# A change to a kernel

A Trainium2 kernel in raw Bass. Each change is traced through the code before it is run; then its result is given, and at the end why.

## The inputs

From the reference program:

~~~python
D_MODEL = 1024
BATCH = 1
SEQ = 512
DEPTH = 2
CHUNK = 64
LEFT_CHUNKS = 8
BAND_CHUNKS = LEFT_CHUNKS + 1
N_HEADS = 16
HEAD_DIM = D_MODEL // N_HEADS
REL_CLIP = 128
LRU_WIDTH = ((4 * D_MODEL // 3 + 127) // 128) * 128
N_LRU_BLOCKS = 16
LRU_BLOCK = LRU_WIDTH // N_LRU_BLOCKS
LRU_C = 8.0
CONV_WIDTH = 4
D_FF = 4 * D_MODEL
N_A_LAYERS = DEPTH // 2
N_B_LAYERS = DEPTH - N_A_LAYERS
EPS = 1e-6
PLE_DIM = 256
HEAD_DIM_2 = 64
DA_HEADS = 4
DA_V = 2 * HEAD_DIM_2
DA_QK = DA_HEADS * 2 * HEAD_DIM_2
DA_WIDTH = DA_HEADS * DA_V
MLA_HEADS = 8
MLA_NOPE = 64
MLA_ROPE = 32
MLA_V = 64
MLA_Q_RANK = 256
MLA_KV_RANK = 128
MLA_WIDTH = MLA_HEADS * MLA_V
SW_HEADS = 8
SW_KV_HEADS = 2
SW_GROUP = SW_HEADS // SW_KV_HEADS
SW_WINDOW = 128
SW_WIDTH = SW_HEADS * HEAD_DIM_2
N_BRANCHES = 3
REL_BUCKETS = 32
REL_MAX_DIST = 128
BIAS_HEADS = DA_HEADS + SW_HEADS
Q_BLOCK = 128
ROPE_THETA = 10000.0
NEG = -1e30
IN_TOTAL = sum(IN_SIZES)
_drawn_inputs = setup_inputs
def setup_inputs(seed=0):
    out = dict(first_inputs(seed))
    for name, value in second_inputs(seed + 1).items():
        if name != "x":
            out[name + "_2"] = value
    return out
def setup_inputs(seed=0):
    import zlib
    import numpy as np
    out = dict(_drawn_inputs(seed))
    spreads = {}
    factors = {'lru_gate_a_b': 8.0,
     'lru_gate_x_b': 8.0,
     'kv_norm_g': 5.972,
     'kv_ada_b': 7.373,
     'k_norm_g': 8.0,
     'q_norm_g': 8.0,
     'rel_bias': 3.472,
     'rel_bias_2': 2.78,
     'da_lambda_2': 4.979,
     'da_subln_2': 18.399,
     'mla_q_norm_2': 8.0,
     'mla_kv_norm_2': 3.44,
     'sw_sinks_2': 35.405,
     'norm_post_2': 3.658}
    for name, (base, spread) in spreads.items():
        noise = np.random.default_rng([zlib.crc32(name.encode()), seed]).standard_normal(out[name].shape)
        drawn = base * np.exp(spread * noise) if base else spread * noise
        out[name] = __import__('jax').numpy.asarray(drawn.astype(out[name].dtype))
    for name, factor in factors.items():
        out[name] = (out[name] * factor).astype(out[name].dtype)
    return out
~~~

## The kernel

This version passes the check below. Parts that the changes do not touch are left out, as marked.

~~~python
from contextlib import ExitStack, contextmanager
import math
import numpy as np
import concourse.bass as bass
from concourse import mybir
F32 = mybir.dt.float32
F32R = mybir.dt.float32r
I32 = mybir.dt.int32
ALU = mybir.AluOpType
ACT = mybir.ActivationFunctionType
AX = mybir.AxisListType.X
P = 128
T = 512
D = 1024
KD = D // P
NT = T // P
W = 1408
KW = W // P
LRU_BLK = 88
UB = 8
NEG = -1e30
EPS = 1e-6
LRU_C = 8.0
HD = 64
MLA_QK = 96
# ... lines 26 to 46 left out
def lru_tiles(j):
    first, last = P * j // LRU_BLK, (P * (j + 1) - 1) // LRU_BLK
    return list(range(LRU_BLK * first // P, (LRU_BLK * (last + 1) - 1) // P + 1))
class Lane:
    def __init__(self, name, eng, sem, plan):
        self.name, self.e, self.sem, self.plan = name, eng, sem, plan
        self.total, self.local, self.in_loop, self.i = 0, 0, None, None
    @contextmanager
    def loop(self, n):
        self.in_loop, self.local = f"{self.name}{self.total}_{self.plan['n']}", 0
        self.plan["n"] += 1
        with self.e.Fori(0, n) as i:
            self.i = i
            yield i
        self.plan["per_iteration"][self.in_loop] = self.local
        self.total += n * self.local
        self.in_loop, self.i, self.local = None, None, 0
    def done(self, ins, ev):
        ins.then_inc(self.sem, 1)
        if self.in_loop is None:
            self.total += 1
        else:
            self.local += 1
        self.plan["events"][ev] = (self.name, self.total + self.local, self.in_loop)
def build(nc, io, plan, counted):
    ctx = ExitStack()
    with ctx:
        def sb(name, shape, dt=F32):
            return ctx.enter_context(nc.sbuf_tensor(name, shape, dt))
        def sem(name):
            return ctx.enter_context(nc.semaphore(name))
        h = sb("h", [P, KD, T])
        xh, xl = sb("xh", [P, KD, T], F32R), sb("xl", [P, KD, T], F32R)
        bh, bl = sb("bh", [P, KW, T], F32R), sb("bl", [P, KW, T], F32R)
        bC, bD, bT = sb("bC", [P, KW, T]), sb("bD", [P, KW, T]), sb("bT", [P, KW, T])
        bS = sb("bS", [P, 4, T])
# ... lines 83 to 85 left out
        bA = sb("bA", [P, 4, T])
        acc = sb("acc", [P, 2, 256])
        vec = sb("vec", [P, NVEC])
        cst = sb("cst", [P, 4, P])
        mod = sb("mod", [P, 112])
        gs = sb("gs", [P, 5, KD])
        sm = sb("sm", [P, 64])
        ps = [ctx.enter_context(nc.psum_tensor(f"ps{b}", [P, T], F32)) for b in range(8)]
        ident, ones, ones64, swap = (cst[:, k, :] for k in range(4))
        SC, SLAM, SBA, SBX, SNM, SRS, SES, SRI, SLN, SSQ = 0, 8, 19, 30, 41, 45, 49, 53, 57, 60
        s_raw = [sem(f"s_raw{p}") for p in range(2)]
        s_hi, s_lo = sem("s_hi"), sem("s_lo")
        s_unit = sem("s_unit")
        s_bank = [sem(f"s_bank{b}") for b in range(4)]
        s_par = sem("s_par")
        s_x = sem("s_x")
        s_a0 = [sem(f"s_a0{k}") for k in range(ADA_FIRST)]
        s_ada = sem("s_ada")
        s_acc = sem("s_acc")
        s_col = sem("s_col")
        s_mod = sem("s_mod")
        s_aux = sem("s_aux")
# ... lines 108 to 113 stand in the diff
        s_exp = sem("s_exp")
        s_w = sem("s_w")
        s_t = sem("s_t")
        s_pt = sem("s_pt")
        s_pv = sem("s_pv")
        s_o = sem("s_o")
        sems = {n: sem(f"lane_{n}") for n in ("pe", "act", "dve", "pool", "sp")}
        block = ctx.enter_context(nc.Block())
        def v(name, k=0, n=1):
            return vec[:, VEC[name] + k:VEC[name] + k + n]
        def vdyn(name, k, n=1):
            return vec[:, bass.ds(VEC[name] + k, n)]
        def program(L):
            pe, act, dve, pool, sp = (L.name == n for n in ("pe", "act", "dve", "pool", "sp"))
            e = L.e
            done = L.done
            U = [0]
            BK = [0, 0, 0, 0]
            NX, NS, NB, NW, AT = [0], [0], [0], [0], [0]
            def need(ev, it=None):
                who, value, in_loop = counted["events"].get(ev, ("dve", 1, None))
                if in_loop is not None:
                    value = value + (L.i if it is None else it) * counted["per_iteration"][in_loop]
                e.wait_ge(sems[who], value)
            def loop(n, *lanes):
                return L.loop(n) if L.name in lanes else _skip()
            def place(u0, it, q):
                return (u0 + q) % 2, (u0 + q) // 2 + it
            def split(u0, it, q):
                p, k = place(u0, it, q)
                if act:
                    e.wait_ge(s_raw[p], 16 * (k + 1))
                    e.wait_ge(s_unit, 2 * k + p - 1)
                    e.activation(wh[p][:], raw[p][:], ACT.Copy).then_inc(s_hi, 1)
                if dve:
                    e.wait_ge(s_hi, 2 * k + p + 1)
                    e.tensor_tensor(wl[p][:], raw[p][:], wh[p][:].bitcast(F32), ALU.subtract)\
                     .then_inc(s_lo, 1)
# ... lines 152 to 155 left out
            def half(u0, it, q, bank, used, part):
                if pe:
                    p, k = place(u0, it, q)
                    if part == 0:
                        e.wait_ge(s_lo, 2 * k + p + 1)
                        e.wait_ge(s_bank[bank], used + 1)
                    for kt in range(KD // 2 * part, KD // 2 * (part + 1)):
                        mm = mm3(ps[bank][:], p, kt, xh[:, kt, :], xl[:, kt, :], kt == 0, kt == KD - 1)
                    if part:
                        mm.then_inc(s_unit, 1)
            def unit_pe(u0, it, q, parts, before=None):
                if not pe:
                    return
                p, k = place(u0, it, q)
                e.wait_ge(s_lo, 2 * k + p + 1)
                for bank, used, blks, tiles, (hi, lo) in parts:
                    e.wait_ge(s_bank[bank], used + 1)
                    for n, (blk, kt) in enumerate(zip(blks, tiles)):
                        if before is not None:
                            before(kt)
                        mm = mm3(ps[bank][:], p, blk, hi[:, kt, :], lo[:, kt, :], n == 0, n == len(blks) - 1)
                mm.then_inc(s_unit, 1)
            def unit_read(u0, it, q):
                e.wait_ge(s_unit, u0 + 2 * it + q + 1)
            FULL = (range(UB), range(KD))
# ... lines 181 to 206 left out
            def ada_load(a):
                e.dma_start(panel, io["ada"][a]).then_inc(s_ada, 16)
# ... lines 209 to 216 left out
            def ada_end(a):
# ... lines 218 to 221 left out
                if dve:
                    e.wait_ge(s_col, a - (ADA_FIRST - 2))
                    if isinstance(a, int):
                        dst, bias = mod[:, 2 * a:2 * a + 2], v("ada_b", 2 * a, 2)
                    else:
                        dst, bias = mod[:, bass.ds(2 * a, 2)], vdyn("ada_b", 2 * a, 2)
                    e.tensor_tensor(dst, ps[6][:, 0:2], bias, ALU.add).then_inc(s_mod, 1)
# ... lines 229 to 266 left out
            def put_all(s, n, make, src, shift, hi, lo):
                for k in range(n + 1):
                    bias = shift(k) if shift and k < n and k % 2 else None
# ... lines 270 to 315 left out
            def last(s, n):
# ... lines 317 to 324 left out
            if sp:
                e.dma_start(vec[:], io["vec"]).then_inc(s_par, 16)
                e.dma_start(cst[:], io["cst"]).then_inc(s_par, 16)
                e.dma_start(h[:], io["x"]).then_inc(s_x, 16)
                for a in range(ADA_FIRST):
                    if a == len(first):
                        for k in range(2):
                            e.dma_start(raw[k][:], io["w"][k]).then_inc(s_raw[k], 16)
                    if a >= len(first):
                        need(f"i{a - len(first)}acc{KD - 1}")
                    e.dma_start(first[a % len(first)], io["ada"][a].rearrange("p a b -> p (a b)")).then_inc(s_a0[a], 16)
# ... lines 336 to 388 left out
            for q in range(2):
                if act:
                    e.wait_ge(s_raw[q], 16)
                    e.activation(wh[q][:], raw[q][:], ACT.Copy).then_inc(s_hi, 1)
                if dve:
                    e.wait_ge(s_hi, q + 1)
                    e.tensor_tensor(wl[q][:], raw[q][:], wh[q][:].bitcast(F32), ALU.subtract).then_inc(s_lo, 1)
            if sp:
                with L.loop(io["units"] // 2 - 1) as i:
                    for p in range(2):
                        e.wait_ge(s_lo, 2 * i + p + 1)
                        e.dma_start(raw[p][:], io["w"][2 * i + (2 + p)]).then_inc(s_raw[p], 16)
# ... lines 401 to 407 left out
            with loop(KW, "pe", "act", "dve", "pool") as it:
# ... lines 409 to 416 left out
                if act:
                    need("Aconv0", it - 1)
                    e.activation(bS[:, 0, :], ps[0][:], ACT.Copy).then_inc(s_bank[0], 1)
# ... lines 420 to 433 left out
                if act:
                    need("Agelu", it - 1)
                    e.activation(bS[:, 1, :], ps[1][:], ACT.Copy).then_inc(s_bank[1], 1)
# ... lines 437 to 471 left out
            for j in range(KW):
# ... lines 473 to 484 left out
                if act:
                    if j >= 2:
                        need(f"G{j - 2}v")
                    e.activation(t1, ps[ba][:], ACT.Tanh, scale=0.5, bias=sm[:, SBA + j:SBA + j + 1]).then_inc(s_bank[ba], 1)
                    e.activation(t2, ps[bx][:], ACT.Tanh, scale=0.5, bias=sm[:, SBX + j:SBX + j + 1]).then_inc(s_bank[bx], 1)
# ... lines 490 to 528 left out
            used = [BK[0], BK[1]]
            if dve:
                ada_stands(ADA_FIRST + KW)
            for j in range(KW):
                if pe:
                    p, k = place(u0, 0, j)
                    e.wait_ge(s_lo, 2 * k + p + 1)
                    for blk in range(UB):
                        m, kt = divmod(UB * j + blk, KW)
# ... lines 538 to 540 left out
                        if kt == 0:
                            e.wait_ge(s_bank[bk], used[bk] + m // 2 + 1)
# ... lines 543 to 547 left out
                for blk in range(UB):
                    m, kt = divmod(UB * j + blk, KW)
# ... lines 550 to 571 left out
            def mlp(s, g2, ada0):
                u0, b = U[0], list(BK)
                with loop(N_FF, "pe", "act", "dve", "pool") as c:
                    it0 = UB * c if not sp else 0
                    for n in range(2 * KD):
# ... lines 577 to 589 left out
                        if up:
                            if act:
                                need(f"{s}y{(n - 2) % KD}", c - (n < 2))
                                e.activation(bS[:, q, :], ps[q][:], ACT.Relu).then_inc(s_bank[q], 1)
# ... lines 594 to 611 left out
            def norm_mod(s, n, src_cols, gain, extra=(), region=bTk, rstd=bT[:, 9, :], fresh=True):
                sh, sc = src_cols
                h_ready()
                mod_gain(s, n, sc, gain)
                norm(s, hk, KD, D, lambda k: gs[:, n, k:k + 1], lambda k: mod[:, sh + k:sh + k + 1], xh, xl,
                     list(extra), region, rstd, fresh)
# ... lines 618 to 621 left out
            o_tok = bD[:, 8, :].rearrange("p (i f) -> p i f", i=NT)
            o_feat, scratch = bD[:, 9, :], bD[:, 10, :]
            def attend(steps, it, before=0, parts=1, fill={}):
                AT[0] += 1
                at = f"at{AT[0]}"
# ... lines 627 to 631 left out
                def scores(n):
                    st = steps[n]
                    for m in range(len(st["q"])):
                        x = xs[n] + m
                        e.wait_ge(s_sread, x0 + (x + 1))
                        e.matmul(ps[2 + x % 2][:, 0:st["nk"]], st["q"][m], st["k"][m], start=True, stop=True)\
                         .then_inc(s_score, 1)
                def maximum(n):
                    st = steps[n]
                    for m in range(len(st["q"])):
                        x = xs[n] + m
                        sc, nm = bD[:, x % 2, 0:st["nk"]], sm[:, SNM + x % 4:SNM + x % 4 + 1]
                        e.wait_ge(s_score, x0 + (x + 2))
                        e.wait_ge(s_exp, x0 + (x + 1))
                        e.scalar_tensor_tensor(sc, ps[2 + x % 2][:, 0:st["nk"]], st["scale"], st["bias"],
                                               ALU.mult, ALU.add).then_inc(s_sread, 1)
                        e.wait_ge(s_sread, x0 + (x + 3))
# ... lines 649 to 699 left out
                def values(n):
                    st = steps[n]
                    e.wait_ge(s_pt, s0 + (n + 3))
                    e.wait_ge(s_o, s0 + (n + 1))
# ... lines 704 to 708 left out
                def results(n):
# ... lines 710 to 713 left out
                    if st.get("lam") is not None:
                        e.wait_ge(s_pv, s0 + (n + 3))
                        e.tensor_copy(st["o"], src).then_inc(s_o, 1)
# ... lines 717 to 725 left out
                    e.tensor_scalar(st["o"], src, ri, None, ALU.mult).then_inc(s_o, 1)
# ... lines 727 to 770 left out
            def copy_out(bank, used, dst):
                if act:
                    e.activation(dst, ps[bank][:], ACT.Copy).then_inc(s_bank[bank], 1)
            def copied(bank, used):
                e.wait_ge(s_bank[bank], used + 2)
            def head_norm(s, bank, used, x, tmp, gain, out, between=lambda: None):
                if act:
                    copied(bank, used)
                    apart()
                    done(e.activation(tmp, x, ACT.Square), s + "hsq")
                between()
                if pe:
                    need(s + "hsq")
                    done(e.matmul(ps[bank][:], ones64, tmp, start=True, stop=True), s + "hsum")
                if act:
                    need(s + "hsum")
                    e.activation(tmp, ps[bank][:], ACT.Sqrt, scale=1.0 / HD, bias=v("eps")).then_inc(s_bank[bank], 1)
                if dve:
                    copied(bank, used + 1)
                    done(e.reciprocal(tmp, tmp), s + "hrs")
                    need(s + "hrs")
                    done(e.scalar_tensor_tensor(out, x, gain, tmp, ALU.mult, ALU.mult), s + "hn")
            def turn_tile(s, bank, used, src, ready):
                if pe:
                    ready()
                    e.wait_ge(s_bank[bank], used + 1)
                    for i in range(NT):
                        mm = e.transpose(ps[bank][:, P * i:P * i + P], src(i), ident)
                    done(mm, s + "tt")
            def by_block(ap):
                return ap.rearrange("p (i f) -> p i f", i=NT)
            if dve:
                ada_stands(N_ADA - 1)
            norm_mod("KV", 2, (96, 104), v("kv_norm_g", 0, 8))
            u0, b = U[0], list(BK)
            with loop(KD // 2, "pe", "act", "dve") as it:
                for q in range(2):
                    unit_pe(u0, it, q, [(q, b[q] + 2 * it, *FULL, (xh, xl))], before=None if q else by_tile("KV"))
                for q in range(2):
                    kt = bC[:, 2 * it + q, :] if L.name in ("pe", "act", "dve") else None
                    if act:
                        unit_read(u0, it, q)
                        need(f"K{q}hn", it - 1)
                        apart()
                    copy_out(q, b[q] + 2 * it, kt)
                    head_norm(f"K{q}", q, b[q] + 2 * it, kt, bS[:, q, :], v("k_g"), kt,
                              lambda: split(u0 + 2, it, q))
# ... lines 818 to 820 left out
            vtok = bT[:, 0:8, :].rearrange("p a b -> p (a b)").rearrange("p (i f) -> p i f", i=NT)
            u0, b = U[0], list(BK)
            with loop(KD // 2, "pe", "act", "dve") as it:
                for q in range(2):
                    unit_pe(u0, it, q, [(q, b[q] + 2 * it, *FULL, (xh, xl))])
                for q in range(2):
                    if act:
                        unit_read(u0, it, q)
                        need(f"V{q}tt", it - 1)
                        if q == 0:
                            need("K1hn", KD // 2 - 1)
                    copy_out(q, b[q] + 2 * it, bS[:, q, :])
                    if act or dve:
                        split(u0 + 2, it, q)
                    turn_tile(f"V{q}", q, b[q] + 2 * it + 1, lambda i: bS[:, q, P * i:P * i + P],
                              lambda: None)
                    if dve:
                        need(f"V{q}tt")
                        if q == 0:
                            stand("KV", KD)
                        e.tensor_copy(vtok[:, :, bass.ds(2 * P * it + P * q, P)], by_block(ps[q][:]))\
                         .then_inc(s_bank[q], 1)
            U[0] += KD
            for q in range(2):
                BK[q] += KD
            bDk = lambda k: bD[:, k, :]
            mod_gain("Q", 3, 56, v("norm1_g", 8, 8))
            norm("Q", hk, KD, D, lambda k: gs[:, 3, k:k + 1], lambda k: mod[:, 48 + k:49 + k], xh, xl, [], bDk,
                 bT[:, 9, :], fresh=False)
            u0, b = U[0], list(BK)
            if act:
                need("V1tt", KD // 2 - 1)
            if act or dve or pe:
                stand("Q", KD)
# ... lines 855 to 914 stand in the diff
                    for q in range(2):
                        unit_pe(u0, it, q, [(q, b[q] + it, *FULL, (bh, bl))])
                        if act:
                            unit_read(u0, it, q)
                        if dve:
                            unit_read(u0, it, q)
                        split(u0 + 2, it, q)
                        if dve:
                            e.scalar_tensor_tensor(h[:, 2 * it + q, :], ps[q][:], mod[:, bass.ds(2 * it + (gcol + q), 1)],
                                                   h[:, 2 * it + q, :], ALU.mult, ALU.add).then_inc(s_bank[q], 1)
                U[0] += KD
# ... lines 926 to 934 stand in the diff
            if act:
                e.wait_ge(s_ada, 16 * (N_ADA - ADA_FIRST + 1))
                e.dma_start(t0.bitcast(I32), io["pos"]).then_inc(s_aux, 16)
            if dve:
                e.wait_ge(s_aux, 16)
                done(e.tensor_copy(sin_t, t0.bitcast(I32)), "R0")
                need("R0")
                invf = vec[R, VEC["inv_freq"]:VEC["inv_freq"] + 1]
                done(e.tensor_scalar(sin_t, sin_t, invf, None, ALU.mult), "R1")
                need("R1")
                done(e.tensor_scalar(t0.bitcast(I32), sin_t, 1 / (2 * math.pi), None, ALU.mult), "R2")
                need("R2")
                done(e.tensor_copy(t1, t0.bitcast(I32)), "R3")
                prev = "R3"
                for n, part in enumerate(TWO_PI):
                    need(prev)
                    done(e.scalar_tensor_tensor(sin_t, t1, -part, sin_t, ALU.mult, ALU.add), f"R4{n}")
                    prev = f"R4{n}"
                need(prev)
                done(e.tensor_scalar(cos_t, sin_t, math.pi / 2, None, ALU.add), "R5")
                need("R5")
                done(e.tensor_scalar(t0, cos_t, PI_IN, 2 * math.pi, ALU.is_gt, ALU.mult), "R6")
                need("R6")
                done(e.tensor_tensor(cos_t, cos_t, t0, ALU.subtract), "R7")
# ... lines 959 to 967 left out
            def rotate(s, bank, used, x, out, tmp):
                if pe:
                    e.wait_ge(s_bank[bank], used + 1)
# ... lines 971 to 978 left out
            def gate_result(s, t, z, th):
                if dve:
# ... lines 981 to 983 left out
                    done(e.scalar_tensor_tensor(o_feat, th, 0.5, o_feat, ALU.mult, ALU.mult), s + "y0")
                put(s, 0, o_feat, bh[:, t, :], bl[:, t, :])
            for l in range(2):
                lam_init = 0.8 - 0.6 * math.exp(-0.3 * l)
                n = f"L{l}"
                h_ready()
                norm(n + "n", hk, KD, D, lambda k: v("pre_g", 8 * l + k), None, xh, xl,
                     [(f"L{l - 1}end",)] if l else [("R9",)], bTk, bT[:, 9, :])
                if dve:
                    dl = v("da_l", 256 * l, 256).rearrange("p (a d) -> p a d", a=4)
                    for m in range(2):
                        done(e.tensor_tensor(scratch[:, HD * m:HD * m + HD], dl[:, 2 * m, :], dl[:, 2 * m + 1, :], ALU.mult), n + "l0")
# ... lines 996 to 1010 left out
                def early_gate(s, u0, m, bank, used, wait=None):
                    def products(part=None):
                        for x in (0, 1) if part is None else (part,):
                            half(u0, 0, m, bank, used, x)
                    def rest():
                        if act:
                            unit_read(u0, 0, m)
                            if wait:
                                wait()
                            e.activation(early[m], ps[bank][:], ACT.Tanh, scale=0.5).then_inc(s_bank[bank], 1)
                        split(u0 + 2, 0, m)
                    return products, rest
                def branch_sum(s, first_branch, stand_event):
# ... lines 1024 to 1026 left out
                    for kind in ("gates4", "sum0", "sum2", "sum4", "gates6", "sum6"):
                        m0 = int(kind[-1])
                        if kind[:-1] == "gates":
                            for m in range(2):
                                unit_pe(u0, 0, n, [(m, b[m] + uses[m], *FULL, (xh, xl))])
                                if act:
# ... lines 1033 to 1035 left out
                                    e.activation(bS[:, m, :], ps[m][:], ACT.Tanh, scale=0.5).then_inc(s_bank[m], 1)
# ... lines 1037 to 1079 left out
                qt, kt, vt, vk, zt, th, zn = (bC[:, k, :] for k in range(7))
                vk = by_block(vk)
                if act:
                    e.dma_start(bC[:, 7:11, :], io["da_bias"]).then_inc(s_bias, 16)
# ... lines 1084 to 1094 left out
                if dve:
                    e.wait_ge(s_bias, 16 * NB[0])
                u0, b = U[0], list(BK)
                def da_head(it, s, prev, units, u0, reg):
# ... lines 1099 to 1103 left out
                    def ready(who):
                        if who == "act":
                            e.wait_ge(s_bank[1], c1 + 1)
                            prev("zz")
                        else:
                            prev("y0")
                    gate_up(s, th, zn, zt, ready)
                    steps = []
                    for i in range(NT):
                        nk = P * (i + 1)
                        steps.append(dict(q=[qt[HD * m:HD * m + HD, P * i:P * i + P] for m in range(2)],
                                          k=[kt[HD * m:HD * m + HD, 0:nk] for m in range(2)], nk=nk, scale=HD ** -0.5,
                                          bias=bC[:, 7 + it, T - nk:T], dv=P, o=o_tok[:, i, :], lam=sm[:, SLN + 2:SLN + 3],
                                          v=[vk[:, m, :] for m in range(i + 1)]))
                    fill = units(it, c0 + 1, c1)
# ... lines 1119 to 1125 left out
                    if act:
                        e.wait_ge(s_o, NS[0] + 4 * reg + (4 + 2))
# ... lines 1128 to 1149 left out
                def next_head(it, c0, c1):
                    s, out = s0, []
                    for q, (bank, used, dst) in enumerate([(0, c0, vt), (1, c1, zn), (0, c0 + 1, qt), (1, c1 + 1, kt)]):
                        def products(q=q, bank=bank, used=used):
                            for part in range(2):
                                half(u0, 2 * it, q, bank, used, part)
                        def rest(q=q, bank=bank, used=used, dst=dst):
                            if act:
                                unit_read(u0, 2 * it, q)
                                if q < 2:
                                    need(s + ("tt0tt", "zz")[q])
                                else:
                                    e.wait_ge(s_score, NX[0] + 8 * it + 9)
                            copy_out(bank, used, dst)
                            split(u0 + 2, 2 * it, q)
# ... lines 1165 to 1207 left out
                if act:
                    need(s + "rk")
                    e.dma_start(bC[:, 10, :], io["mask"]).then_inc(s_bias, 16)
# ... lines 1211 to 1214 left out
                qn, kv, qt = ([bC[:, k + g, :] for g in range(2)] for k in (0, 2, 4))
                zn, th, zt, vk, mask = (bC[:, k, :] for k in range(6, 11))
                vk = by_block(vk)
                qk_hl, kv_hl = (bh[:, 8:10, :], bl[:, 8:10, :]), (bh[:, 10:11, :], bl[:, 10:11, :])
                def low_rank(s, u0, it, g, c0, c1, ready):
                    def products():
                        if pe:
                            if g == 0:
                                p, k = place(u0, it, 0)
                                e.wait_ge(s_lo, 2 * k + p + 1)
                            else:
                                p = place(u0, it, 0)[0]
                            e.wait_ge(s_bank[0], c0 + (g + 1))
                            for m in range(2):
                                mm = mm3(ps[0][:], p, 2 * g + m, qk_hl[0][:, m, :], qk_hl[1][:, m, :], m == 0, m == 1)
                            done(mm, f"{s}q{g}")
                            e.wait_ge(s_bank[1], c1 + (g + 1))
                            mm = mm3(ps[1][:], p, 4 + g, kv_hl[0][:, 0, :], kv_hl[1][:, 0, :], True, True)
                            if g:
                                mm.then_inc(s_unit, 1)
                            else:
                                done(mm, f"{s}k{g}")
                    def rest():
                        if act:
                            need(f"{s}q{g}")
                            ready(g)
                            copy_out(0, c0 + g, qn[g])
                            if g:
                                unit_read(u0, it, 0)
                            else:
                                need(f"{s}k{g}")
                            copy_out(1, c1 + g, kv[g])
                        if g and (act or dve):
                            split(u0 + 2, it, 0)
                    return products, rest
                for g in range(2):
                    products, rest = low_rank(s + "p", u0, 0, g, b[0], b[1], lambda g: (stand(s + "q", 2), stand(s + "k", 1)))
# ... lines 1252 to 1261 left out
                if dve:
                    e.wait_ge(s_bias, 16 * NB[0])
                u0, b = U[0], list(BK)
                s0 = s
                def mla_pair(it, s, prev, units, reg):
# ... lines 1267 to 1270 left out
                    if dve:
                        e.wait_ge(s_score, NX[0] + 8 * reg + 1)
# ... lines 1273 to 1283 left out
                    def ready(who):
                        if who == "act":
                            e.wait_ge(s_bank[0], c0 + 1)
                            prev("zz")
                        else:
                            prev("y0")
                    gate_up(s, th, zn, zt, ready)
                    steps = []
                    for g in range(2):
                        for i in range(NT):
                            nk = P * (i + 1)
                            steps.append(dict(q=[qt[g][0:MLA_QK, P * i:P * i + P]], k=[ks[g][0:MLA_QK, 0:nk]], nk=nk,
                                              scale=MLA_QK ** -0.5, bias=mask[:, T - nk:T], dv=HD,
# ... lines 1297 to 1304 left out
                    if pe:
                        e.wait_ge(s_o, NS[0] + 8 * reg + (8 + 2))
# ... lines 1307 to 1310 left out
                    if dve:
                        need(s + "ot")
                        prev("lo0")
                        e.tensor_copy(o_feat, ps[1][:]).then_inc(s_bank[1], 1)
                        copied(1, c1 + 4)
                    gated(s, it, zt)
                def next_pair(it, c0, c1):
                    s = s0
                    def ready(g):
                        need(f"{s}{g}rc")
                        need(f"{s}t{g}tt")
                    def products(part):
                        return lambda: half(u0, it, 1, 0, c0 + 2, part)
                    def rest():
                        if act:
                            unit_read(u0, it, 1)
                            need(s + "zz")
                        copy_out(0, c0 + 2, zn)
                        split(u0 + 2, it, 1)
                    return {0: low_rank(s, u0, it, 0, c0, c1, ready), 2: low_rank(s, u0, it, 1, c0, c1, ready),
                            4: (products(0), lambda: None), 6: (products(1), rest)}
                def early_gates(ug, c0, c1, last):
                    fill = {}
                    for m in range(4):
                        products, rest = early_gate(s0, ug, m, m % 2, (c0, c1)[m % 2] + m // 2, last if m == 3 else None)
# ... lines 1336 to 1353 left out
                kt, qt, vt, vk, zt, th, zn = (bC[:, k, :] for k in range(7))
                vk = by_block(vk)
                bi = bC[:, 7:11, :].rearrange("p a b -> p (a b)").rearrange("p (h k) -> p h k", h=8)
                if act:
# ... lines 1358 to 1360 left out
                    e.dma_start(bC[:, 7:11, :], io["sw_bias"]).then_inc(s_bias, 16)
# ... lines 1362 to 1378 left out
                if dve:
                    e.wait_ge(s_bias, 16 * NB[0])
                u0, b = U[0], list(BK)
                def sw_pair(it, s, prev, units, reg):
                    c0, c1 = b[0] + it, b[1] + 2 * it
                    def ready(who):
                        if who == "act":
                            e.wait_ge(s_bank[1], c1 + 1)
                            prev("zz")
                        else:
                            prev("y0")
                    gate_up(s, th, zn, zt, ready)
                    steps = []
                    for g in range(2):
                        r = slice(HD * g, HD * g + HD)
                        for i in range(NT):
                            k0 = P * max(i - 1, 0)
                            nk = P * (i + 1) - k0
                            at = 8 * l + 4 * g + it
                            steps.append(dict(q=[qt[r, P * i:P * i + P]], k=[kt[r, k0:k0 + nk]], nk=nk, scale=HD ** -0.5,
                                              bias=bi[:, 4 * g + it, 2 * P - nk:2 * P], dv=HD, o=o_tok[:, i, r],
# ... lines 1400 to 1406 left out
                    fill, tail = units(it, c0, c1)
                    attend(steps, reg, fill=fill)
                    tail()
                    if pe:
                        e.wait_ge(s_o, NS[0] + 8 * reg + (8 + 2))
                    used = c1 + (1 if not isinstance(it, int) else 2)
                    if pe:
                        e.wait_ge(s_bank[1], used + 1)
# ... lines 1415 to 1417 left out
                    if dve:
                        need(s + "ot")
                        prev("lo0")
                        e.tensor_copy(o_feat, ps[1][:]).then_inc(s_bank[1], 1)
                        copied(1, used)
                    gated(s, it, zt)
                def next_window(it, c0, c1):
                    def products(q, bank, used, part):
                        return lambda: half(u0, it, q, bank, used, part)
                    def rest(q, bank, used, dst):
                        def evaluate():
                            if act:
                                unit_read(u0, it, q)
                                if q == 0:
                                    need(s0 + "zz")
                                else:
                                    e.wait_ge(s_score, NX[0] + 8 * it + 9)
                            copy_out(bank, used, dst)
                            split(u0 + 2, it, q)
                        return evaluate
# ... lines 1438 to 1454 left out
                if act:
                    e.wait_ge(s_unit, U[0])
                    e.dma_start(bD[:, 0:2, :], io["ple"][l]).then_inc(s_aux, 16)
# ... lines 1458 to 1465 left out
                with loop(KD // 2, "pe", "act", "dve") as it:
                    for q in range(2):
# ... lines 1468 to 1472 left out
                        if act:
                            e.activation(bC[:, 2 * it + q, :], ps[q][:], ACT.Copy).then_inc(s_bank[q], 1)
# ... lines 1475 to 1498 left out
                for q in range(2):
# ... lines 1500 to 1509 left out
                    if act:
                        for m in range(4):
# ... lines 1512 to 1515 left out
                            e.activation(bT[:, 4 * q + m, :], ps[m][:], ACT.Copy).then_inc(s_bank[m], 1)
# ... lines 1517 to 1527 left out
                with loop(KD // 2, "pe", "act", "dve") as it:
                    for q in range(2):
# ... lines 1530 to 1534 left out
                        if act:
                            need(f"{s}m{q}", it - 1)
                            e.activation(bS[:, q, :], ps[q][:], ACT.Tanh, scale=0.5).then_inc(s_bank[q], 1)
# ... lines 1538 to 1549 left out
            if sp:
                need("L1end")
                e.dma_start(io["out"], h[:]).then_inc(s_out, 16)
                e.wait_ge(s_out, 16)
                for p in range(2):
                    e.wait_ge(s_raw[p], 16 * (io["units"] // 2))
            assert U[0] + 2 == io["units"], U[0]
        for eng, name in ((block.sync, "sp"), (block.tensor, "pe"), (block.scalar, "act"),
                          (block.vector, "dve"), (block.gpsimd, "pool")):
# ... lines 1559 to 1654 left out
def _features(x):
    return np.ascontiguousarray(np.asarray(x).reshape(-1, P).T)
def _vectors(a):
    def rows(x):
        return np.broadcast_to(np.asarray(x).reshape(1, -1), (P, np.asarray(x).size))
    freq = np.zeros((P, 1), np.float32)
    half = (MLA_QK - ROPE0) // 2
    f = (np.float32(10000.0) ** (-np.arange(half, dtype=np.float32) / half)).astype(np.float32)
    freq[ROPE0:MLA_QK, 0] = np.concatenate([f, f])
    two = lambda x: np.concatenate([x, x])
    parts = dict(
        c=_features(a["c"]), ada_b=np.concatenate([_features(a["ada_b"]), _features(a["kv_ada_b"])], 1),
        norm1_g=_features(a["norm1_g"]), norm2_g=_features(a["norm2_g"]), kv_norm_g=_features(a["kv_norm_g"]),
        conv_w=_features(a["lru_conv_w"]), conv_b=_features(a["lru_conv_b"]), ga_b=_features(a["lru_gate_a_b"]),
        gx_b=_features(a["lru_gate_x_b"]), lam=_features(a["lru_lambda"]), k_g=_features(two(a["k_norm_g"])),
        q_g=_features(two(a["q_norm_g"][0])), pre_g=_features(a["norm_pre_2"]), post_g=_features(a["norm_post_2"]),
        mq_g=_features(a["mla_q_norm_2"]), mkv_g=_features(a["mla_kv_norm_2"]), subln=_features(a["da_subln_2"]),
        sinks=rows(a["sw_sinks_2"]), da_l=rows(a["da_lambda_2"]), inv_freq=freq,
        eps=np.full((P, 1), EPS, np.float32))
    return np.ascontiguousarray(np.concatenate([parts[k] for k in VEC], 1))
# ... lines 1675 to 1679 left out
def _biases(a):
    p, j = np.arange(P)[:, None], np.arange(T)[None, :]
    rel = p - (j - (T - P))
    chunk = a["rel_bias"][0][:, np.clip(rel, -128, 128) + 128]
    chunk = np.where((p < 64) & (j >= T - 64), np.float32(NEG), chunk)
    table = a["rel_bias_2"]
    da = np.where(rel < 0, np.float32(NEG), np.moveaxis(table[_bucket(rel)][..., :4], -1, 0))
    mask = np.where(rel < 0, np.float32(NEG), np.float32(0)).astype(np.float32)
    rel = P + p - np.arange(2 * P)[None, :]
    sw = np.where((rel < 0) | (rel >= 128), np.float32(NEG), np.moveaxis(table[_bucket(rel)][..., 4:], -1, 0))
    return [np.ascontiguousarray(x.astype(np.float32)) for x in (chunk, da, mask, sw)]
def kernel(**inputs):
    import concourse.bacc as bacc
    from concourse.bass_utils import run_bass_kernel_spmd
    a = {k: np.asarray(x) for k, x in inputs.items()}
    tiles = lambda x: np.ascontiguousarray(x.T.reshape(-1, P, T).transpose(1, 0, 2))
    stream = _stream(a)
    ada = np.concatenate([a["ada_w"][0], a["ada_w"][1], a["kv_ada_w"], np.zeros((D, 256), np.float32)], 1)
    ada = np.ascontiguousarray(ada.reshape(KD, P, N_ADA + 1, 256).transpose(2, 1, 0, 3))
    cst = np.zeros((P, 4, P), np.float32)
    cst[:, 0] = np.eye(P)
    cst[:, 1] = 1.0
    cst[:HD, 2, :HD] = 1.0
    cst[HD:, 2, HD:] = 1.0
    for m in range(16):
        cst[ROPE0 + 16 + m, 3, ROPE0 + m] = -1.0
        cst[ROPE0 + m, 3, ROPE0 + 16 + m] = 1.0
    chunk, da, mask, sw = _biases(a)
# ... lines 1708 to 1714 stand in the diff
        nc = bacc.Bacc("TRN2", target_bir_lowering=False, num_devices=1)
        io = {k: nc.dram_tensor(f"in_{k}", x.shape, mybir.dt.from_np(x.dtype), kind="ExternalInput").ap()
              for k, x in ins.items()}
        io["out"] = nc.dram_tensor("out", (P, KD, T), F32, kind="ExternalOutput").ap()
        io["units"] = stream.shape[0]
        plan = {"events": {}, "per_iteration": {}, "n": 0}
        build(nc, io, plan, counted)
        counted = plan
    r = run_bass_kernel_spmd(nc, [{f"in_{k}": x for k, x in ins.items()}], core_ids=[0])
    out = r.results[0]["out"]
    return np.ascontiguousarray(out.transpose(1, 0, 2).reshape(D, T).T)[None]
~~~

## The check

Each version is built for the chip and then run in the instruction-level simulator with its race detector on. The run must end, and the outputs must be finite and agree with the reference within bounds. A version can fail by a data race, a semaphore race, a deadlock, NaN or inf, wrong values, a read of memory that it has not written, or a refusal by the build. The simulator fills memory that was never written with NaN and refuses most reads of bytes that still belong to an earlier tile.

## Change 1, to the kernel above

~~~diff
--- before.py
+++ after.py
@@ -108,6 +108,7 @@
         s_bias = sem("s_bias")
         s_out = sem("s_out")
         s_apart = sem("s_apart")
+        s_ready = sem("s_ready")
         s_score = sem("s_score")
         s_sread = sem("s_sread")
         s_nm = sem("s_nm")
@@ -855,60 +856,103 @@
             if pe:
                 e.wait_ge(s_bank[0], b[0] + 1)
                 e.wait_ge(s_bank[1], b[1] + 1)
-            with loop(KD // 2, "pe", "act", "dve", "pool") as it:
-                if act:
-                    e.wait_ge(s_sread, NX[0] + 16 * it + 2)
-                    for n in range(4):
-                        e.dma_start(bS[:, n, :], io["attn_bias"][4 * it + n]).then_inc(s_bias, 16)
-                for u in range(2):
-                    j = 2 * it + u if L.name != "sp" else 0
-                    used = b[u] + 3 * it if L.name != "sp" else 0
-                    qt, kt = bC[:, 8 + u, :], bC[:, 10, :]
-                    unit_pe(u0, it, u, [(u, used, *FULL, (xh, xl))])
+            qts, kts = [bC[:, 8 + u, :] for u in range(2)], [bT[:, 8 + 2 * u, :] for u in range(2)]
+            def bias_load(j, u):
+                e.dma_start(bS[:, 2 * u:2 * u + 2, :], io["attn_bias"][j]).then_inc(s_bias, 16)
+            def prepare(s, it, q, scored):
+                u, j = q % 2, 2 * it + q
+                used = b[u] + 3 * it + 3 * (q // 2)
+                qt, kt = qts[u], kts[u]
+                def first_half():
+                    half(u0, it, q, u, used, 0)
+                def second_half():
+                    half(u0, it, q, u, used, 1)
+                def evict():
                     if act:
-                        unit_read(u0, it, u)
-                    if act or dve:
-                        split(u0 + 2, it, u)
+                        unit_read(u0, it, q)
+                        scored()
+                    copy_out(u, used, qt)
                     if act:
-                        e.wait_ge(s_score, NX[0] + 16 * it + (8 * u + 1))
-                    copy_out(u, used, qt)
-                    head_norm(f"Q{u}", u, used, qt, scratch, v("q_g"), qt)
+                        copied(u, used)
+                        done(e.activation(scratch, qt, ACT.Square), s + "hsq")
+                    split(u0 + 2, it, q)
+                def head_sums():
+                    if pe:
+                        need(s + "hsq")
+                        done(e.matmul(ps[u][:], ones64, scratch, start=True, stop=True), s + "hsum")
+                def finish():
+                    if act:
+                        need(s + "hsum")
+                        e.activation(scratch, ps[u][:], ACT.Sqrt, scale=1.0 / HD, bias=v("eps")).then_inc(s_bank[u], 1)
                     if dve:
-                        e.wait_ge(s_score, NX[0] + 16 * it + (8 * u + 1))
-                        done(e.tensor_copy(kt, bC[:, j, :]), f"Q{u}k")
-                    if pe:
-                        need(f"Q{u}k")
-                    steps = []
-                    for g in range(2):
-                        for i in range(NT):
-                            nk, r = P * (i + 1), slice(HD * g, HD * g + HD)
-                            steps.append(dict(
-                                q=[qt[r, P * i:P * i + P]], k=[kt[r, 0:nk]], nk=nk, scale=HD ** -0.5,
-                                bias=bS[:, 2 * u + g, T - nk:T], dv=HD, o=o_tok[:, i, HD * g:HD * g + HD],
-                                v=[vtok[:, m, bass.ds(P * j + HD * g, HD)] for m in range(i + 1)]))
-                    if dve:
-                        e.wait_ge(s_bias, 64 * it + 64)
-                        need(f"Q{1 - u}tt", it - (u == 0))
-                    attend(steps, it, u, 2)
-                    def ready():
-                        e.wait_ge(s_o, NS[0] + 16 * it + (8 * u + 8 + 2))
-                    turn_tile(f"Q{u}", u, used + 2, lambda i: o_tok[:, i, :], ready)
-                    if act:
-                        need(f"Q{u}tt")
-                        need(f"Q{1 - u}olo", it - (u == 0))
-                        copy_out(u, used + 2, o_feat)
-                        copied(u, used + 2)
+                        copied(u, used + 1)
+                        done(e.reciprocal(scratch, scratch), s + "hrs")
+                        need(s + "hrs")
+                        done(e.scalar_tensor_tensor(qt, qt, v("q_g"), scratch, ALU.mult, ALU.mult), s + "hn")
+                        scored()
+                        e.tensor_copy(kt, bC[:, j, :]).then_inc(s_ready, 1)
+                return (first_half, lambda: None), (second_half, evict), (head_sums, finish)
+            def chunk_pair(s, it, u, prev, fill, more):
+                j = 2 * it + u
+                used = b[u] + 3 * it
+                if act and more:
+                    e.wait_ge(s_sread, NX[0] + 16 * it + (8 * u + 2))
+                    e.wait_ge(s_bias, 16 * j + 16)
+                    bias_load(j + 1, 1 - u)
+                if pe:
+                    e.wait_ge(s_ready, j + 1)
+                steps = []
+                for g in range(2):
+                    for i in range(NT):
+                        nk, r = P * (i + 1), slice(HD * g, HD * g + HD)
+                        at = P * j + HD * g
+                        cols_ = slice(at, at + HD) if isinstance(j, int) else bass.ds(at, HD)
+                        steps.append(dict(
+                            q=[qts[u][r, P * i:P * i + P]], k=[kts[u][r, 0:nk]], nk=nk, scale=HD ** -0.5,
+                            bias=bS[:, 2 * u + g, T - nk:T], dv=HD, o=o_tok[:, i, HD * g:HD * g + HD],
+                            v=[vtok[:, m, cols_] for m in range(i + 1)]))
+                if dve:
+                    e.wait_ge(s_bias, 16 * j + 16)
+                    prev("tt")
+                attend(steps, it, u, 2, fill=fill)
+                def ready():
+                    e.wait_ge(s_o, NS[0] + 16 * it + (8 * u + 8 + 2))
+                turn_tile(s, u, used + 2, lambda i: o_tok[:, i, :], ready)
+                if act:
+                    need(s + "tt")
+                    prev("olo")
+                    copy_out(u, used + 2, o_feat)
+                    copied(u, used + 2)
+                    if L.in_loop:
                         apart()
-                        done(e.activation(bh[:, j, :], o_feat, ACT.Copy), f"Q{u}ohi")
-                    if pool:
-                        need(f"Q{u}ohi")
-                        done(e.tensor_tensor(bl[:, j, :], o_feat, bh[:, j, :].bitcast(F32), ALU.subtract), f"Q{u}olo")
+                    done(e.activation(bh[:, j, :], o_feat, ACT.Copy), s + "ohi")
+                if pool:
+                    need(s + "ohi")
+                    done(e.tensor_tensor(bl[:, j, :], o_feat, bh[:, j, :].bitcast(F32), ALU.subtract), s + "olo")
+            if act:
+                bias_load(0, 0)
+            for products, rest in prepare("Qp", 0, 0, lambda: None):
+                products()
+                rest()
+            def pair_of(it, u, s, prev, last=False):
+                def scored():
+                    e.wait_ge(s_score, NX[0] + 16 * it + (8 * u + 1))
+                fill = {} if last else dict(zip((1, 3, 5), prepare(f"{s}P{u}", it, u + 1, scored)))
+                chunk_pair(f"{s}{u}", it, u, prev, fill, not last)
+            with loop(KD // 2 - 1, "pe", "act", "dve", "pool") as it:
+                if not sp:
+                    pair_of(it, 0, "Q", lambda ev: need("Q1" + ev, it - 1))
+                    pair_of(it, 1, "Q", lambda ev: need("Q0" + ev))
+            if not sp:
+                it = KD // 2 - 1
+                pair_of(it, 0, "Ql", lambda ev: need("Q1" + ev, it - 1))
+                pair_of(it, 1, "Ql", lambda ev: need("Ql0" + ev), last=True)
             U[0] += KD
             for q in range(2):
                 BK[q] += 3 * KD // 2
             NX[0] += 64
             NS[0] += 64
-            NB[0] += 16
+            NB[0] += 8
             def residual(s, gcol):
                 u0, b = U[0], list(BK)
                 with loop(KD // 2, "pe", "act", "dve") as it:
@@ -926,9 +970,9 @@
                 for q in range(2):
                     BK[q] += KD // 2
             if pe:
-                need("Q1olo", KD // 2 - 1)
+                need("Ql1olo")
             residual("AO", 64)
-            norm_mod("M1n", 4, (72, 80), v("norm2_g", 8, 8), [("Q1olo", KD // 2 - 1)])
+            norm_mod("M1n", 4, (72, 80), v("norm2_g", 8, 8), [("Ql1olo",)])
             mlp("M1", 88, None)
             R = slice(ROPE0, MLA_QK)
             cos_t, sin_t, t0, t1 = bA[R, 0, :], bA[R, 1, :], bA[R, 2, :], bA[R, 3, :]
@@ -1708,7 +1752,7 @@
     ins = dict(w=stream, ada=ada, vec=_vectors(a), cst=cst, x=tiles(a["x"][0]),
                ple=np.stack([tiles(a["p_2"][l, 0]) for l in range(2)]),
                pos=np.ascontiguousarray(np.broadcast_to(a["positions_2"].astype(np.int32), (MLA_QK - ROPE0, T))),
-               attn_bias=chunk, mask=mask, da_bias=np.ascontiguousarray(da.transpose(1, 0, 2)),
+               attn_bias=np.ascontiguousarray(chunk.reshape(KD, 2, P, T).transpose(0, 2, 1, 3)), mask=mask, da_bias=np.ascontiguousarray(da.transpose(1, 0, 2)),
                sw_bias=np.ascontiguousarray(sw.transpose(1, 0, 2)).reshape(P, 4, T))
     counted = {"events": {}, "per_iteration": {}}
     for _ in range(2):
~~~

### Trace

1. Hunks in order.
 - Semaphores: `s_ready` is new.
 - Attention block: K copies move from `bC[:, 10]` to `kts` = `bT[:, 8]` and `bT[:, 10]`. Queries stay in `bC[:, 8]` and `bC[:, 9]`. Bias loads become one DMA per head pair into `bS[:, 2u:2u+2]`.
 - Same block: preparation of pair j+1 becomes fills 1, 3, 5 of pair j's `attend`. It uses bank `q % 2`, `scratch` and events `Qp`, `QP0`, `QP1`, `QlP0`.
 - Same block: the loop has 3 trips plus a static tail, and `NB` grows by 8.
 - Residual and M1n waits: `Q1olo` becomes `Ql1olo`.
 - Host: `attn_bias` is regrouped.

2. Bias layout. `chunk` is (16, 128, 512); reshape to (8, 2, 128, 512) and transpose to (8, 128, 2, 512). `io["attn_bias"][j]` is [128, 2, 512], the shape of `bS[:, 2u:2u+2, :]`. Slot 2u+g receives head 2j+g. The old form put head 4it+n in slot n, and `bS[:, 2*u+g]` read head 4it+2u+g = 2j+g. The heads agree.

3. Can a bias load overwrite a slot still being read? `maximum` increments `s_sread` and waits for x0+(x+3), so the credit starts at 2. A pair has 2 x 4 = 8 scores. The load of j+1 into the slots of j-1 waits for NX+8j+2. At j=1 that is NX+10, reached when x=7 of pair 0 is done; at j=6 it is NX+50, reached after x=47. Closed exactly. For `bias_load(0, 0)`, the last visible users of `bS[:, 0]` and `bS[:, 1]` are the V transposes, and act passes `need("V1tt", KD // 2 - 1)` first.

4. Can two DMAs on `s_bias` be confused? Load j+1 is issued after `s_bias >= 16*j+16`, so at most one is outstanding. DVE waits for 16, 32, ..., 128, which are full counts. The total is 8 x 16 = 128, matching `NB[0] += 8`. The Trainium skill's DMA page warns of shared semaphores with two DMAs in flight; that does not arise here.

5. Units and trips. The prologue prepares j=0. Loop it=0 prepares 1 and 2, it=1 prepares 3 and 4, it=2 prepares 5 and 6. The tail prepares 7 and then nothing. That is 8 units, equal to `U[0] += KD`. For q=2, `place` gives parity u0%2 and k = (u0+2)//2+it, the right unit. `split(u0 + 2, it, q)` follows `unit_read` of unit u0+j, so the rewritten `wh`/`wl` half is already consumed.

6. Bank counts. For q=2 on bank 0, `used` = b0+3it+3. The three uses of pair (it,0) are the copy at b0+3it, the Sqrt at +1 and the turned copy at +2. `half` part 0 waits for used+1 = b0+3it+4, which is the count after that last copy. For q=1 on bank 1, `used` = b1+3it and the previous pair's three uses are done. At j=7, `used` = b1+9, matching `chunk_pair` in the tail. The sums matmul waits for `hsq`, which follows the copy out on act. `finish` waits for used+3 before DVE reads. No bank is written under a reader.

7. Can the new query or key overwrite what pair j-1 still reads? `scored` waits for NX+8j+1. `s_score` starts at 1 (`x0 + (x + 2)`), so this means all 8j scores are done. Act waits before the copy to `qt`; DVE waits before the copy to `kt`. Pair j uses the other parity. For j=0 in the prologue, `vtok` holds `bT[:, 0:8]` and rstd is `bT[:, 9]`, so 8 and 10 are apart from both.

8. Does PE see both `qt` and `kt`? `s_ready` is incremented by the `kt` copy only; the write of `qt` by `hn` is the preceding DVE instruction with its own increment. The skill's VectorE page says the next DVE op waits for the pipe to empty and its PSUM page says the queue is strict FIFO, so `s_ready` follows `hn` in completion. DVE reads `qt` and `scratch` in `hn` after `need(s + "hrs")`. The wait j+1 matches one increment per prepare, from 0.

9. `scratch` has one copy. Can act's Square for j+1 overwrite it while `hn` of pair j reads? Act first passes `unit_read` for unit j+1. PE finishes that unit inside `attend` of pair j, after `e.wait_ge(s_ready, j + 1)`, which follows `hn` of pair j. The wait chain closes it. A remaining question is whether `attend` itself touches `bD[:, 10]` or `bT[:, 8]`/`bT[:, 10]`. Its printed part uses `bD[:, x % 2]`, and the output is `bD[:, 8]`; lines 649 to 699 are left out, so this stays unproved.

10. Does an engine wait on its own future? PE at fill 3 completes the second half; act evicts it and signals `hsq`; PE at fill 5 waits for `hsq`. Act's Sqrt waits for `hsum` from fill 5's product, and DVE waits for the Sqrt. Each dependence goes from an earlier fill or from product to rest, the form that `low_rank` uses with its `unit_read`. PE's first half needs bank b+3it+3 free, given by act's `copy_out` of pair j-1, which act reaches before pair j's fills. The dispatch lines of `attend` are left out, but no cycle appears in the printed dependences.

11. Previous-pair waits. At it=0, `need("Q1tt", it - 1)` asks for total+local-per_iteration, at most the count before the loop. In the tail, it-1 = 2 is the last trip of a 3-trip loop. `need("Q0" + ev)` uses the current trip, and `Ql0` is static. DVE waits `prev("tt")` before refilling `o_tok`; act waits `prev("olo")` before refilling `o_feat`. Both names exist.

12. Is the missing `apart()` in `evict` a fault? The body of `apart` is left out. The K loop's uses stand before activations with a loop-indexed operand; in `evict` both `qt` and `scratch` are static. The loop-indexed `bh[:, j, :]` write keeps `apart()` in the loop. RAW from copy to Square is covered by `copied(u, used)` = used+2. No fault is shown.

13. Ends. `Ql1olo` is the last pool event, so the residual sees all of `bh` and `bl`. The ends `NX += 64` and `NS += 64` equal 8 pairs x 8. `vtok` columns use a plain slice for integer j and `bass.ds` otherwise, with the same start P*j+HD*g. The operands are SBUF or PSUM forms already in use on those engines.

14. Weighing: no counter disagrees and every reuse has a wait. The riskiest access is act's Square into the single `scratch` during the previous pair's attention, closed by `unit_read` behind PE's `e.wait_ge(s_ready, j + 1)`. The residual risk is a hidden user of `scratch` or of the two `bT` rows inside `attend`. The forecast is that the version passes.

Verdict before the run: it passes the check (chance of passing: 80 in 100).

### Result

The version passed the check.

## Why change 1 passed

A near version failed with a semaphore race:

~~~text
SemaphoreRace: DVE (I-18010) waits for semaphore $124 s_bias >= 16, which can be met by Activation (I-8691) (incremented it to 16) and also by Activation (I-8719) (incremented it to 32): on hardware the wait may pass after either.
~~~

From that version to this one:

~~~diff
--- before.py
+++ after.py
@@ -898,4 +898,5 @@
                 if act and more:
                     e.wait_ge(s_sread, NX[0] + 16 * it + (8 * u + 2))
+                    e.wait_ge(s_bias, 16 * j + 16)
                     bias_load(j + 1, 1 - u)
                 if pe:
~~~

The weakest place is `s_bias`, which every bias load shares. For pair 0, act's other guard is `e.wait_ge(s_sread, NX[0] + 16 * it + (8 * u + 2))`, that is NX+2. The count already stands there before any score is read, since `maximum` waits for `x0 + (x + 3)` after its own increment. That guard protects the slots but does not hold back load 1.

`e.wait_ge(s_bias, 16 * j + 16)` does hold it back: load j+1 is issued only once load j has its full 16. So at most one load is in flight, and DVE's wait for `16 * j + 16` can be met only by load j.

The near version lacks just that line. Its message says DVE's wait `s_bias >= 16` can be met by Activation I-8691 (to 16) and also by I-8719 (to 32). These are likely `bias_load(0, 0)` and the first `bias_load(j + 1, 1 - u)`.

The rule is in the message. The Trainium skill's DMA page gives the chip side: with two DMAs in flight on one semaphore, the later one's early engine completions can fill the count before the earlier data has landed. Neither version was run on a chip.

The trace in hindsight. The forecast was right. Step 4 decided it: at most one load outstanding, 8 x 16 = 128. Step 3 called the slot guard "Closed exactly", which holds for slots, but it did not test j=0, where NX+2 is already met, and at every j only step 4's line orders the loads.

Step 8 is overstated: "the next DVE op waits for the pipe to empty". The VectorE page adds that an op not held starts earlier and that the gap is no data-visibility fence. The pass settles this order for the simulator only; the chip order was not run.

Steps 9, 10 and 12 rested partly on left-out lines of `attend` and `apart`. The pass settles those doubts for the checker. Step 14 named `scratch` as the riskiest access; the near failure was at `s_bias`.

To carry over. When a change prefetches the next DMA on a semaphore that a consumer also waits on, check on every trip that the earlier load's full count is awaited before the next load is issued; a buffer-free guard that starts with credit may already be met.
